# A change to a kernel

A Trainium2 kernel in raw Bass. Each change is traced through the code before it is run; then its result is given, and at the end why.

## The inputs

From the reference program:

~~~python
D_MODEL = 2048
BATCH = 1
SEQ = 512
DEPTH = 1
MEM_LEN = 256
MIX_W = D_MODEL
LRU_W = MIX_W // 4
LRU_BLOCKS = 4
LRU_CONV = 4
LRU_C = 8.0
ML_W = 3 * MIX_W // 8
ML_HEADS = 4
ML_DH = ML_W // ML_HEADS
ML_QKV_BLOCK = 4
ML_CONV = 4
ML_CHUNK = 128
MO_W = MIX_W - LRU_W - ML_W
MO_HEADS = 6
MO_DH = MO_W // MO_HEADS
MOBA_BLOCK = 256
MOBA_TOPK = 3
MOBA_Q_CHUNK = 16
XA_HEADS = 4
XA_DH = 128
XA_W = XA_HEADS * XA_DH
RMS_EPS = 1e-6
LN_EPS = 1e-5
NEG_INF = -1e30
SPLIT_SIZES = (LRU_W, LRU_W, ML_W, ML_W, ML_W, ML_HEADS, ML_HEADS, MO_W, MO_W, MO_W, MO_W)
IN_COLS = sum(SPLIT_SIZES)
SPLIT_POINTS = tuple(int(v) for v in np.cumsum(SPLIT_SIZES)[:-1])
N_MEM = 256
EPS = 1e-6
NEG = -1e30
POOL_WINDOWS = (2, 4, 8, 16)
POOL_GROUPS = 4
POOL_GW = D_MODEL // 8
POOL_W = POOL_GROUPS * POOL_GW
SWA_CONFIGS = ((128, 1), (512, 4), (2048, 16))
SWA_GROUPS = 3
SWA_HPG = 4
SWA_HEADS = SWA_GROUPS * SWA_HPG
HEAD_DIM = 128
SWA_QKV = SWA_HEADS * HEAD_DIM
BLK = 128
GLA_HEADS = 4
def setup_inputs(seed=0):
    out = dict(first_inputs(seed))
    for name, value in second_inputs(seed + 1).items():
        if name != "x":
            out[name + "_2"] = value
    return out
def setup_inputs(seed=0):
    import zlib
    import numpy as np
    out = dict(_drawn_inputs(seed))
    spreads = {}
    factors = {'lru_ba': 8.0,
     'lru_bx': 8.0,
     'ml_conv_b': 3.846,
     'ml_bi': 8.0,
     'ml_norm_g': 5.972,
     'xa_norm_g': 8.0,
     'mem_norm_g': 8.0,
     'g_mem_2': 8.0,
     'pool_scale_2': 21.849,
     'w_alpha_2': 4.757,
     'b_alpha_2': 8.0,
     'g_gla_2': 8.0,
     'w_br_swa_2': 3.183}
    for name, (base, spread) in spreads.items():
        noise = np.random.default_rng([zlib.crc32(name.encode()), seed]).standard_normal(out[name].shape)
        drawn = base * np.exp(spread * noise) if base else spread * noise
        out[name] = jnp.asarray(drawn.astype(out[name].dtype))
    for name, factor in factors.items():
        out[name] = (out[name] * factor).astype(out[name].dtype)
    return out
~~~

## The kernel

This version passes the check below. Parts that the changes do not touch are left out, as marked.

~~~python
from contextlib import ExitStack
import concourse.bass as bass
from concourse import mybir
ALU = mybir.AluOpType
ACT = mybir.ActivationFunctionType
AX = mybir.AxisListType.X
F32 = mybir.dt.float32
F32R = mybir.dt.float32r
U32 = mybir.dt.uint32
P = 128
T = 512
NT = T // P
D = 2048
KT = D // P
M = 256
# ... lines 16 to 29 left out
GLA_HEADS, GLA_DK, GLA_DV, GLA_CHUNK = 4, 128, 256, 64
# ... lines 31 to 37 left out
PHASES = [("kv", 32, 2), ("lru", 16, 8), ("ml", 36, 18), ("moba", 48, 24), ("wout", 32, 16),
# ... lines 39 to 72 left out
        self.sem, self.names = sem, names.split()
# ... lines 74 to 76 left out
class Chain:
    def __init__(self, eng, sem):
        self.eng, self.sem, self.base, self.n = eng, sem, 0, 0
# ... lines 80 to 83 left out
    def inc(self, ins):
        ins.then_inc(self.sem, 1)
        self.n += 1
    def enter(self, i, per):
        self.before = self.base + self.n
        self.per, self.base, self.n = per, self.before + i * per, 0
# ... lines 90 to 92 left out
def build(nc, a, out, stop=None):
    with ExitStack() as ctx:
        base = (nc.sbuf_base + 63) // 64 * 64
        place = [base]
        def take(size):
            at = place[0]
            place[0] += (size + 63) // 64 * 64
            return at
        def at(name, shape, offset, dt=F32):
            return nc.alloc_sbuf_tensor_at(name, shape, dt, offset=offset)
        def keep(name, shape, dt=F32):
# ... lines 104 to 106 left out
            return at(name, shape, take(n), dt)
        class Region:
            def __init__(self, *stretches):
                self.stretches = [list(s) for s in stretches]
            def __call__(self, name, shape, dt=F32):
# ... lines 112 to 115 left out
                for s in self.stretches:
                    if s[0] + n <= s[1]:
                        s[0] += n
                        return at(name, shape, s[0] - n, dt)
# ... lines 120 to 123 left out
        ht_hi = at("ht_hi", [P, KT, T], ht_hi_at, F32R)
        ht_lo = at("ht_lo", [P, KT, T], ht_lo_at, F32R)
# ... lines 126 to 128 left out
        xy_at = take(KT * T * 4)
        xy = at("xy", [P, KT, T], xy_at)
        kv1_at = take(8192)
        k1, v1 = at("k1", [P, 4, M], kv1_at), at("v1", [P, 4, 2, P], kv1_at + 4096)
        kv2_at = take(8192)
        k2, v2 = at("k2", [P, 4, M], kv2_at), at("v2", [P, 4, 2, P], kv2_at + 4096)
        dist = keep("dist", [P, T])
        ident = keep("ident", [P, P])
# ... lines 137 to 150 left out
        S = [psum(f"s{i}") for i in range(4)]
        TB = [psum("t0"), psum("t1")]
        def sem(name):
            return ctx.enter_context(nc.semaphore(name))
# ... lines 155 to 171 left out
        def wait(eng, ev, name, task=0):
            eng.wait_ge(ev.sem, ev.value(name, task))
        pro = Region((m_at, m_end))
        mem_tok = pro("mem_tok", [P, 4, D])
        x_t = at("x_t", [P, KT, T], m_at)
        stack = [pro(f"stack{i}", [P, P]) for i in range(3)]
        lru_wa, lru_wx = pro("lru_wa", [P, 4, P]), pro("lru_wx", [P, 4, P])
        x_tok = at("x_tok", [P, NT, D], xy_at)
# ... lines 180 to 182 left out
        unread = at("unread", [P, D], kv1_at)
        r_diag = at("r_diag", [P, 8, P], kv2_at)
        x_n = [at(f"x_n{i}", [P, T], kv2_at + 4096 + 2048 * i) for i in range(2)]
# ... lines 186 to 190 left out
        ml = Region((m_at, m_at + 27648), (m_at + 32768, m_end))
        mb = Region((m_at + 27648, m_at + 32768))
        m_up, m_uc = ml("m_up", [P, 3 + T]), ml("m_uc", [P, T])
        m_q, m_k = ml("m_q", [P, 4, T]), ml("m_k", [P, 3, T])
# ... lines 195 to 208 stand in the diff
        a_st = mo("a_st", [P, 12])
        a_strip = mo("a_strip", [P, T])
        nrm = Region((m_at, m_end))
# ... lines 212 to 215 left out
        b_l = [nrm("b_l0", [P, 1024]), at("b_l1", [P, 1024], m_at + 8192)]
# ... lines 217 to 221 left out
        gf_row = at("gf_row", [P, D], m_at)
        lr_at = m_at + 7 * 2048
        lr_raw, lr_w = at("lr_raw", [P, KT, 16], lr_at), at("lr_w", [P, KT * 32 + 96], lr_at + 1024, F32R)
        x3u = at("x3u", [P, NT, T], lr_at + 4096 + 64)
        n_diag = at("n_diag", [P, NT, P], o_at)
        g_vt = at("g_vt", [P, NT, GLA_HEADS * GLA_DV], xy_at)
# ... lines 228 to 239 stand in the diff
        e_th, e_tmp = [mg("e_th0", [P, T]), mg("e_th1", [P, T])], mg("e_tmp", [P, T])
        yh = at("yh", [P, 8, T], m_at, F32R)
        yl = at("yl", [P, 8, T], m_at + 16384, F32R)
        y_f = at("y_f", [P, 8, T], m_at + 16384)
# ... lines 244 to 255 left out
        p_w = at("p_w", [P, 4, 2, 2, P], kv1_at)
# ... lines 257 to 265 left out
        c_l = at("c_l", [P, 1024], kv1_at)
        c_pt = at("c_pt", [P, 2, T], kv1_at + 4096)
        x3t = at("x3t", [P, NT, D], m_at)
        g_row = at("g_row", [P, D], m_at + 32768)
        y_tok = at("y_tok", [P, NT, D], xy_at)
# ... lines 271 to 282 left out
        def need(eng, s, n):
            if ready(n):
                eng.wait_ge(s, n)
# ... lines 286 to 295 left out
        in_ss, in_root, in_rec, in_diag, r_rows, r_mem_kept = [sem(f"in_{n}") for n in "ss root rec diag rows mem_kept".split()]
# ... lines 297 to 301 left out
        mlg_pe, mlg_act, mlg_dve = events("mlg_pe", "gates g"), events("mlg_act", "ln rows gc"), \
            events("mlg_dve", "rows")
        ml_pe = events("ml_pe", "qk0 v0 qk1 v1 qk2 la0 lb0 v2 o0 la1 o1 sa0 sb0 sc0 lb1 num0 o2 sa1 sb1 sc1 num1 "
                       "y0 y1 y2")
        ml_act = events("ml_act", "th0 q0 th1 vt0 q1 th2 vt1 q2 o0 f0 d0 vt2 o1 f1 d1 o2 z0 z1 root z2")
# ... lines 307 to 312 stand in the diff
        gla_yd = events("gla_yd", "y0 y1")
        lr_in, lr_hi, lr_ready, glr_done, glr_kept = [sem(n) for n in "lr_in lr_hi lr_ready glr_done glr_kept".split()]
        gv_done, gv_act, gv_dve = sem("gv_done"), sem("gv_act"), sem("gv_dve")
# ... lines 316 to 326 left out
        ml_gate, ml_conv, ml_var = events("ml_gate", "rows"), sem("ml_conv"), sem("ml_var")
# ... lines 328 to 333 left out
        def m_ew(hh, kt, t, n=1):
# ... lines 335 to 345 left out
        BANKS = [S, [proj[0], proj[1], TB[0], TB[1]]]
        VB = [[TB[0], TB[1], proj[0], proj[1]], S]
        MEM_V, MEM_K, X_BANK = [proj, S[0:2]], [TB, S[2:4]], [proj[0], proj[1], TB[0], TB[1]]
# ... lines 349 to 351 left out
        def gla_kv(c):
            bank = (S[1], S[2], S[3], TB[1])[2 * (c % 2) + c // 4]
# ... lines 354 to 364 left out
        def stack_rows(eng, s, part=slice(None)):
            rows, r = [], 0
            for name, n in STACKS[s]:
                rows.append((name, r, n))
                r += n
            for name, r, n in rows[part]:
# ... lines 371 to 374 left out
        def _(sp):
            def half(b, j, src, n=P, ks=8, off=0, s=None):
                slot = j % RING
                if s is None:
                    need(sp, lo_done, th(b, j) - RING)
# ... lines 380 to 393 left out
            def kv_rows(j):
                need(sp, lo_done, j + 1 - RING)
# ... lines 396 to 429 left out
            for pair in range(ML_PAIRS):
                for u in range(9):
                    c = (C_ML_U, C_ML_O, C_ML_Z)[u // 3] + 384 * pair + P * (u % 3)
                    unit(H4["ml"], 18 * pair + 2 * u, w1, c)
# ... lines 434 to 465 left out
            def merge_loads(name, w_branch, branch):
# ... lines 467 to 469 left out
                def body(b, i, last=False):
                    for t in range(4):
                        if t < 3 or not last:
                            gate(b, 2 + 3 * t, i * 4 + (t + 1))
                        half(b, 4 + 3 * t if t < 3 or not last else 11, w_branch[:, bass.ds((i * 4 + t + 1) * P - P, P)])
# ... lines 475 to 542 left out
        def _(pe):
            def bank_wait(b, q):
                need(pe, bank_free[q % 2], b + q // 2)
            def accumulate(b, j, dst, kts, kk, hi, lo, cols, first, last, fresh=None, done=True, step=1, part=False):
                slot = j % RING
                pe.wait_ge(lo_done, th(b, j))
                for n, kt in enumerate(kts):
# ... lines 550 to 554 left out
                    for m, (w, x) in enumerate(((wh, hi), (wh, lo), (wl, hi))):
                        ins = pe.matmul(dst, w, x[:, kt, c0:c1], start=first and n == 0 and m == 0,
                                        stop=last and n == len(kts) - 1 and m == 2)
# ... lines 558 to 572 left out
            def transposes(dst, srcs):
                for n, src in enumerate(srcs):
                    k, m = src.shape
                    ins = pe.transpose(dst[0:m, n * P:n * P + k], src, ident[0:k, 0:k])
# ... lines 577 to 580 left out
            def params(dst, stacks):
                at_col = 0
                for s in stacks:
                    n = sum(x[1] for x in STACKS[s])
                    ins = pe.transpose(dst[:, at_col:at_col + n], stack[s][0:n, :], ident[0:n, 0:n])
# ... lines 586 to 629 left out
            for n in range(WARM):
                pe.transpose(S[3][:, n % NT * P:n % NT * P + P], ident[:], ident[:])
# ... lines 632 to 681 left out
            qb = Q2["ml"]
            for pr in range(ML_PAIRS):
                def signal(ins, name):
                    assert ml_pe.names.index(name) == order[0], name
                    order[0] += 1
                    ins.then_inc(ml_pe.sem, 1)
                order = [0]
                h0, q0 = 18 * pr, 9 * pr
                def ml_unit(u, behind={}):
                    unit(H4["ml"], h0 + 2 * u, qb, q0 + u, behind=behind)
                def ml_qkv(x):
# ... lines 693 to 701 left out
                    for m, src in enumerate((m_uc[:], m_uc[:], m_up[:, 3:3 + T])):
                        ins = pe.matmul(S[m][:], m_bd[:, m, x, :], src, start=True, stop=True)
                    signal(ins, f"qk{x}")
                def ml_v(x):
# ... lines 706 to 708 left out
                    signal(transposes(TB[0], blocks(m_hf[:, x * T:(x + 1) * T])), f"v{x}")
                def ml_o(x):
# ... lines 711 to 717 left out
                    signal(transposes(TB[(1, 0, 0)[x]], blocks((m_uc, m_up, m_uc)[x][:, 3 * (x % 2):3 * (x % 2) + T])), f"o{x}")
                def ml_rows(hh):
                    h = 2 * pr + hh
                    if hh:
                        wait(pe, ml_act, "d0", pr)
# ... lines 723 to 734 stand in the diff
                    wait(pe, ml_dve, "k2", pr)
                    wait(pe, ml_act, "q2", pr)
                    for name, bank, parts in (("a", (S[0], S[2]), ((0, 0),)), ("b", (S[1], S[3]), ((1, 0), (3, 384))),
                                              ("c", (S[2], TB[1]), ((2, 0),))):
# ... lines 739 to 749 left out
                        signal(ins, f"s{name}{hh}")
                def ml_num(hh):
# ... lines 752 to 756 left out
                    signal(ins, f"num{hh}")
                def ml_y():
                    wait(pe, ml_dve, "hn", pr)
                    for x in range(3):
                        signal(transposes(S[x], [m_hr[:, c, x * P:(x + 1) * P] for c in range(NT)]), f"y{x}")
                ml_unit(0, {} if pr else {2: lambda: lru_gates(LRU_BLOCKS - 1)})
                if pr == 0:
                    wait(pe, ml_gate, "rows")
# ... lines 765 to 776 left out
                if pr == 0:
                    wait(pe, mlg_act, "rows")
                    transposes(TB[1], blocks(m_g)).then_inc(mlg_pe.sem, 1)
# ... lines 780 to 803 left out
            def probs_t(n, l, geo, ts):
                offs = [sum(g[1] for g in geo[:t]) * P for t in range(NT)]
                for t in ts:
# ... lines 807 to 809 left out
                    transposes(TB[t % 2], [l[:, offs[t] + x * P:offs[t] + (x + 1) * P] for x in range(geo[t][1])]
# ... lines 811 to 819 left out
            def v_t(y, v):
                pe.wait_ge(*y)
                transposes(TB[0], blocks(v)).then_inc(att_vt, 1)
            def tok(t):
                return lambda b: t[:, b * P:(b + 1) * P]
            def moba_head(b, qb, i, last=False):
# ... lines 826 to 833 left out
                unit(b, 6, qb, 3, behind={1: moba_scores} if last else {
                    1: moba_scores, 11: lambda: moba_probs(i, (0, 1)), 14: lambda: moba_probs(i, (2, 3))})
                if not last:
# ... lines 837 to 884 left out
            def xa_probs(h, ts):
                n = (A_XA + h) * 4
                for t in ts:
# ... lines 888 to 890 left out
                    transposes(TB[t % 2], [b_l[h % 2][:, (2 * t + blk) * P:(2 * t + blk + 1) * P] for blk in range(2)]
# ... lines 892 to 914 left out
            token_sums(Z_X1 + KT, n_acc, TB[1])
# ... lines 916 to 990 left out
            for blk in range(2):
                for t in range(NT):
                    ins = v_rows(blk, t, [KT - 2, KT - 1])
# ... lines 994 to 1001 stand in the diff
                for p2 in range(4):
                    o = (S[0], TB[0])[p2 // 2]
                    c0 = (p2 % 2) * 256
# ... lines 1005 to 1018 left out
            def gla_scores(i):
                wait(pe, gla_dve, "kk", i)
                transposes(TB[0], blocks(g_kk)).then_inc(gla_pe.sem, 1)
# ... lines 1022 to 1033 left out
            def low_rank():
                pe.wait_ge(lr_ready, 1)
                pe.wait_ge(gv_act, 2)
                narrow(TB[1][:], lr_w, 32, HT_H2).then_inc(glr_done, 1)
            for i in range(GLA_HEADS):
                last = i == GLA_HEADS - 1
# ... lines 1040 to 1043 left out
                else:
                    unit(b, 0, qb, 0, fresh=HT_H2, among=low_rank)
                    pe.wait_ge(gv_dve, 2)
                    pe.wait_ge(glr_kept, 1)
# ... lines 1048 to 1051 left out
                unit(b, 4, qb, 2, among=(lambda: gla_scores(i)) if last else None)
                if last:
# ... lines 1054 to 1058 left out
                if last:
# ... lines 1060 to 1062 left out
            def merge(name, yh0, behind=None):
# ... lines 1064 to 1068 left out
                def four(i, begun=True, last=False):
                    b, qb = i * 3 + b0, i * 4 + q0
                    for t in range(4):
                        if t < 3 or not last:
# ... lines 1073 to 1075 left out
                        if t < 3 or not last:
                            branch(b, 4 + 3 * t, qb, 2 * t + 1, proj[1])
                        else:
                            branch(b, 11, qb, 2 * t + 1, TB[0])
# ... lines 1080 to 1114 left out
            def swa_probs(i, x):
# ... lines 1116 to 1119 left out
                transposes(TB[x % 2], [w_l[:, c:c + P] for c in range(c0, c1, P)]).then_inc(swa_pe.sem, 1)
# ... lines 1121 to 1234 left out
        def _(act):
# ... lines 1236 to 1284 left out
            for kt in range(KT):
# ... lines 1286 to 1296 left out
                if 12 <= kt < 14:
                    act.wait_ge(in_rec, 1)
                    for t in range(4 * kt - 48, 4 * kt - 44):
                        act.activation(r_diag[:, t, :], ident[:], ACT.Copy, scale=r_in[:, t:t + 1]).then_inc(in_diag, 1)
# ... lines 1301 to 1374 left out
            for pr in range(ML_PAIRS):
                order = [0]
                def signal(ins, name):
                    assert ml_act.names.index(name) == order[0], name
                    order[0] += 1
                    ins.then_inc(ml_act.sem, 1)
# ... lines 1381 to 1425 left out
                def ml_far(hh):
                    wait(act, mlg_act, "gc")
                    wait(act, ml_pe, f"la{hh}", pr)
# ... lines 1429 to 1460 left out
                if pr == 0:
                    wait(act, mlg_dve, "rows")
# ... lines 1463 to 1465 left out
                if pr == 0:
                    wait(act, mlg_pe, "g")
                    act.activation(m_gc[:], TB[1][:].rearrange("p (c n) -> p c n", n=P), ACT.Copy).then_inc(mlg_act.sem, 1)
# ... lines 1469 to 1504 left out
            def copies(n, pt, geo):
                for t, (b0, nb) in enumerate(geo):
                    act.wait_ge(att_p, n * 4 + t + 1)
                    act.activation(pt[:, b0:b0 + nb, t * P:(t + 1) * P], TB[t % 2][:, 0:nb * P].rearrange("p (b n) -> p b n", n=P),
# ... lines 1509 to 1512 left out
            def moba_head(b, i, begun, last=False):
# ... lines 1514 to 1522 left out
                act.activation(a_vt[:], TB[0][:], ACT.Copy).then_inc(att_vc, 1)
# ... lines 1524 to 1528 left out
                if last:
# ... lines 1530 to 1589 left out
            def xa_copies(h, ts):
                for t in ts:
                    act.wait_ge(att_p, (A_XA + h) * 4 + t + 1)
                    act.activation(b_pt[:, t * M:(t + 1) * M], TB[t % 2][:, 0:M], ACT.Copy).then_inc(att_c, 1)
# ... lines 1594 to 1601 left out
            act.activation(x_r, TB[1][:, 0:16].rearrange("p (t c) -> p t c", c=4)[:, :, 0], ACT.Sqrt, scale=1.0 / D,
                           bias=eps_rms).then_inc(norm_root, 1)
            act.dma_start(gf_row[:], a["final_norm_g"].rearrange("(o d) -> o d", o=1).to_broadcast([P, D])).then_inc(gf_in, 16)
# ... lines 1605 to 1631 left out
            def x2_square(g, t):
                act.wait_ge(x2_t, 4 * g + t + 1)
                need(act, x2_sq, 4 * g + t)
                act.activation(n_t0[:], S[t][:], ACT.Square, accum_out=n_ss[:, 4 * t + g:4 * t + g + 1]).then_inc(x2_sq, 1)
            def x3_square(g, t):
                act.wait_ge(x3_kept, 4 * g + t + 1)
                need(act, x2_sq3, 4 * g + t)
# ... lines 1639 to 1667 left out
            act.wait_ge(x2_ms, 1)
            act.activation(small[:, 40:48], small[:, 40:48], ACT.Sqrt).then_inc(x2_root, 1)
            act.wait_ge(lr_in, 16)
# ... lines 1671 to 1678 stand in the diff
            def v_kept(blk):
                for t in range(2):
                    act.wait_ge(gv_done, 4 * blk + t + 1)
                    act.activation(g_vt[:, t, blk * T:blk * T + T], VB[blk][t][:], ACT.Copy, scale=r_h2[:, t:t + 1]
                                   ).then_inc(gv_act, 1)
            for k in range(KT):
                ahead(H4["gv"], k + 2, 1)
                if k == KT - 2:
# ... lines 1687 to 1692 stand in the diff
                b0, q0 = H4[name], Q2[name]
                def gate(b, j, q, n, t):
                    unit_in(b, j + 1)
                    need(act, bank_free[1], q)
# ... lines 1697 to 1699 left out
                def four(i, last=False):
                    b = i * 3 + b0
                    for t in range(4):
                        if t < 3 or not last:
# ... lines 1704 to 1719 left out
            def gla_root(i):
                wait(act, gla_pe, "o", i)
                for p2 in range(4):
                    o = (S[0], TB[0])[p2 // 2][:, (p2 % 2) * 256:(p2 % 2) * 256 + 256]
# ... lines 1724 to 1729 left out
            def gla_kkt(i):
                wait(act, gla_pe, "kk", i)
                act.activation(g_kkt[:], TB[0][:].rearrange("p (c n) -> p c n", n=P), ACT.Copy).then_inc(gla_kkt_done, 1)
            def gla_logs(i):
                act.wait_ge(gla_zp, i + 1)
# ... lines 1735 to 1740 left out
            def gla_exps(i):
                act.wait_ge(gla_bc, i + 1)
                link.inc(act.activation(g_e[:], g_b[:], ACT.Exp, scale=1.0 / 16))
                link.inc(act.activation(g_y[:], g_b[:], ACT.Exp, scale=-1.0 / 16))
                link.inc(act.activation(g_x[:], g_x[:], ACT.Exp, scale=1.0 / 16))
                act.activation(g_dec[i % 2], g_b[:].rearrange("p (c n) -> p c n", n=64)[:, :, 63], ACT.Exp,
                               scale=1.0 / 16).then_inc(gla_ex, 1)
            for i in range(GLA_HEADS):
                last = i == GLA_HEADS - 1
# ... lines 1750 to 1759 left out
                else:
                    ahead(b, 2)
# ... lines 1762 to 1767 stand in the diff
                else:
                    gla_gate(i, 0)
# ... lines 1770 to 1772 left out
                if not last:
# ... lines 1774 to 1815 left out
            def swa_copy(i, x):
                wait(act, swa_pe, f"p{x}", i)
                c0, c1 = SWA_SETS[x]
                act.activation(w_pt[:, x % 2, 0:c1 - c0], TB[x % 2][:, 0:c1 - c0], ACT.Copy).then_inc(swa_act.sem, 1)
# ... lines 1820 to 1823 left out
            def swa_head(b, i, before):
                for g in range(SWA_GROUPS + 1):
# ... lines 1826 to 1843 left out
                    act.activation(w_vt[:, g, :], TB[0][:], ACT.Copy).then_inc(att_vc, 1)
# ... lines 1845 to 1880 left out
            def merge_sm_gate(b, qb, i, t, x):
                unit_in(b, 5 * t + 1 + 2 * x)
                need(act, bank_free[x], qb + 2 * t)
# ... lines 1884 to 1938 left out
            act.dma_start(g_row[:], a["g_post_2"][0:1, :].to_broadcast([P, D])).then_inc(g_row_in, 16)
            def y2_squares(fb, t):
                need(act, y2_act, 4 * fb + t)
# ... lines 1942 to 1965 left out
            link(act.activation(y_v, eps_rms.to_broadcast([P, 4]), ACT.Sqrt))
# ... lines 1967 to 1970 left out
        def _(dve):
            link = Chain(dve, dve_chain)
            MUL, ADD, SUB, MAX, MIN = ALU.mult, ALU.add, ALU.subtract, ALU.max, ALU.min
# ... lines 1974 to 1990 left out
            def mem_low(k):
                dve.wait_ge(mem_hi, k + 1)
                dve.scalar_tensor_tensor(ht_lo[:, k, 0:M], S[k % 2][:, 0:M], col("mem_norm_g", k),
                                         ht_hi[:, k, 0:M].bitcast(F32), MUL, SUB).then_inc(mem_ready[0], 1)
            def mem_both(k):
# ... lines 1996 to 1998 left out
                dve.scalar_tensor_tensor(ht_lo[:, k, M:T], src, col("g_mem", k), ht_hi[:, k, M:T].bitcast(F32), MUL, SUB
# ... lines 2000 to 2024 left out
            def mem_keys(x):
                for b, bank in enumerate(MEM_K[x]):
                    rows = r_mem[:, M * x:M * x + M].rearrange("p (o n) -> p o n", o=1).to_broadcast([P, 2, M])
                    ins = dve.tensor_tensor((k1, k2)[x][:, 2 * b:2 * b + 2, :], bank[:].rearrange("p (h n) -> p h n", n=M),
                                            rows, MUL)
# ... lines 2030 to 2041 left out
            def low(t, base, ht0, k):
                dve.wait_ge(norm_hi, ht0 + k + 1)
                dve.wait_ge(norm_t, base + k + 1)
                dve.tensor_tensor(ht_lo[:, k, :], t[k % 2][:], ht_hi[:, k, :].bitcast(F32), SUB).then_inc(ht_ready, 1)
# ... lines 2046 to 2065 left out
            link.inc(dve.memset(mlg_w[:, KT * 16:].bitcast(F32), 0.0))
# ... lines 2067 to 2082 left out
            def lru_back(qb, i):
# ... lines 2084 to 2087 left out
                link.inc(dve.tensor_scalar(l_a[:], l_q[:], -1.0, 1.0, MUL, ADD))
                dve.scalar_tensor_tensor(l_s[:], l_q[:], 2.0, l_q[:], SUB, MUL).then_inc(lru_dve.sem, 1)
# ... lines 2090 to 2096 left out
            lru_front(H4["lru"], Q2["lru"], 0)
            dve.wait_ge(mlg_hi, 1)
            hi8 = mlg_w[:, 0:KT * 16].rearrange("p (k n) -> p k n", n=16)
# ... lines 2100 to 2105 stand in the diff
            link(dve.tensor_scalar(mask4, block_of, 0.0, None, ALU.is_le))
            link(dve.scalar_tensor_tensor(mask4, block_of, -3.0, mask4, ALU.is_ge, MUL))
            def ml_blocks(pr):
                for m in range(3):
                    for x in range(3):
                        src = m_wd[:, m, 3 * pr + x:3 * pr + x + 1, :].to_broadcast([P, 32, 4])
                        link.inc(dve.tensor_tensor(m_bd[:, m, x, :].rearrange("p (b o) -> p b o", o=4), src, mask4, MUL))
# ... lines 2113 to 2122 left out
            dve.tensor_copy(gate_rows[0:16, :], S[3][0:16, :]).then_inc(ml_gate.sem, 1)
            lru_back(LRU_BLOCKS - 1 + Q2["lru"], LRU_BLOCKS - 1)
            wait(dve, lru_dve, "y", LRU_BLOCKS - 1)
            phase_end()
            link.inc(dve.memset(m_q[64:P, 1, :], 0.0))
# ... lines 2128 to 2133 stand in the diff
                order = [0]
                def signal(ins, name):
                    assert ml_dve.names.index(name) == order[0], name
                    order[0] += 1
                    ins.then_inc(ml_dve.sem, 1)
# ... lines 2139 to 2142 left out
                def ml_conv_silu(x):
# ... lines 2144 to 2148 left out
                    conv(m_uc[:], m_up, lambda j: par[:, PARAM["ml_conv_w"] + 6 * j + k:PARAM["ml_conv_w"] + 6 * j + k + 1],
                         col("ml_conv_b", k)).then_inc(ml_conv, 1)
                    wait(dve, ml_act, f"th{x}", pr)
                    signal(dve.scalar_tensor_tensor(m_uc[:], m_hf[:, x * T:(x + 1) * T], 1.0, m_uc[:], ADD, MUL), f"uc{x}")
                def ml_kv(x):
                    wait(dve, ml_pe, f"qk{x}", pr)
                    signal(dve.tensor_scalar(m_k[:, x, :], S[1][:], 0.5 * ML_DH ** -0.5, None, MUL), f"k{x}")
                    signal(dve.tensor_copy(m_hf[:, x * T:(x + 1) * T], S[2][:]), f"v{x}")
                def ml_ot(x):
                    wait(dve, ml_pe, f"o{x}", pr)
                    t0 = four(TB[(1, 0, 0)[x]][:])
                    if x == 0:
                        ins = dve.tensor_scalar(m_h[:, :, 0, 0:P], t0, 1.0, 0.5, ADD, MUL)
                    elif x == 1:
                        link.inc(dve.tensor_scalar(m_h[:, :, 0, P:ML_DH], t0[:, :, 0:64], 1.0, 0.5, ADD, MUL))
# ... lines 2164 to 2166 left out
                    signal(ins, f"ot{x}")
                def ml_weights(hh):
                    wait(dve, ml_act, f"d{hh}", pr)
                    for name, bank, at0, n in (("a", (S[0], S[2]), 0, T), ("b", (S[1], S[3]), T, T),
                                               ("c", (S[2], TB[1]), 2 * T, T // 2)):
                        wait(dve, ml_pe, f"s{name}{hh}", pr)
                        e = m_e[hh][:, at0:at0 + n]
                        signal(dve.tensor_tensor(e, bank[hh][:, 0:n], e, MUL), f"e{name}{hh}")
                def ml_heads(hh):
# ... lines 2176 to 2180 left out
                    for x in range(2):
                        ins = dve.scalar_tensor_tensor(dd[:, 2 * x:2 * x + 2], dens[x], -1.0, m_gc[:, 2 * x:2 * x + 2, k0],
                                                       MUL, MAX)
                        if x == 0:
                            link.inc(ins)
                    link(ins)
                    for x in range(2):
                        ins = dve.tensor_tensor(dd[:, 2 * x:2 * x + 2], dd[:, 2 * x:2 * x + 2], dens[x], MAX)
                        if x == 0:
                            link.inc(ins)
                    link(ins)
                    link(dve.reciprocal(dd, dd))
                    for t in range(NT):
                        h = m_h[:, t, hh, :]
                        ins = dve.scalar_tensor_tensor(h, m_out(hh, t)[:, 0:ML_DH], dd[:, t:t + 1], h, MUL, MUL)
                        if t < NT - 1:
                            link.inc(ins)
                    signal(ins, f"h{hh}")
                def ml_spread(hh):
                    wait(dve, ml_dve, f"h{hh}", pr)
                    dve.wait_ge(dve_chain, link.base + link.n)
                    for t in range(NT):
                        ins = dve.bn_stats(m_sm[:, 6 * t:6 * t + 6], m_h[:, t, hh, :])
                        if t < NT - 1:
                            link.inc(ins)
                    link(ins)
                    for t in range(NT):
                        ins = dve.bn_aggr(m_mv[:, 2 * t + hh, :], m_sm[:, 6 * t:6 * t + 6])
                        if t < NT - 1:
                            link.inc(ins)
# ... lines 2211 to 2219 left out
                if pr == 0:
                    wait(dve, mlg_act, "ln")
                    link(dve.scalar_tensor_tensor(r_f[0:4, :], r_f[0:4, :], 0.0, r_b[0:4, :], MIN, SUB))
                    for c in range(NT):
                        cc = slice(c * P, (c + 1) * P)
                        link(dve.tensor_tensor_scan(r_b[0:4, cc], ones[0:4, :], r_f[0:4, cc],
                                                    r_b[0:4, c * P - 1:c * P] if c else 0.0, MUL, ADD))
                    link(dve.tensor_tensor(m_g[0:4, :], r_ig[0:4, :], r_b[0:4, :], SUB))
# ... lines 2228 to 2233 stand in the diff
                wait(dve, ml_pe, "v2", pr)
                ml_ot(0)
                ml_ot(1)
# ... lines 2237 to 2250 left out
                for k in range(8):
                    h = m_h[:, k // 2, k % 2, :]
                    ins = dve.tensor_scalar(h, h, m_mv[:, k, 0:1], rs[:, k:k + 1], SUB, MUL)
                    if k < 7:
                        link.inc(ins)
                signal(ins, "hn")
                ml_z(2)
                for x in range(3):
# ... lines 2259 to 2263 left out
                    if x < 2:
                        link.inc(ins)
                signal(ins, "y")
# ... lines 2267 to 2311 left out
            def lows(x, ht0, scale, tiles=range(KT)):
                for k in tiles:
                    dve.wait_ge(norm_hi, ht0 + k + 1)
                    hi = ht_hi[:, k, :].bitcast(F32)
                    if scale is None:
                        ins = dve.tensor_tensor(ht_lo[:, k, :], x[:, k, :], hi, SUB)
                    else:
                        ins = dve.scalar_tensor_tensor(ht_lo[:, k, :], x[:, k, :], scale, hi, MUL, SUB)
# ... lines 2320 to 2337 left out
            def x1_lows(ks):
                for k in ks:
                    dve.wait_ge(norm_hi, HT_X1 + k + 1)
                    dve.scalar_tensor_tensor(ht_lo[:, k, :], xy[:, k, :], col("xa_norm_g", k), ht_hi[:, k, :].bitcast(F32),
                                             MUL, SUB).then_inc(ht_ready, 1)
# ... lines 2343 to 2356 left out
            def rounded(y, hi, lo, y_from):
                dve.wait_ge(yh_hi, y_from)
                dve.tensor_tensor(lo, y, hi.bitcast(F32), SUB).then_inc(yh_ready, 1)
# ... lines 2360 to 2385 left out
            link.inc(dve.memset(lr_w[:, KT * 32:].bitcast(F32), 0.0))
# ... lines 2387 to 2393 left out
            def u_low(k):
                dve.wait_ge(norm_hi, HT_U + k + 1)
                dve.scalar_tensor_tensor(ht_lo[:, k, :], xy[:, k, :], col("g_pre", k), ht_hi[:, k, :].bitcast(F32),
                                         MUL, SUB).then_inc(ht_ready, 1)
# ... lines 2398 to 2420 left out
            for t in range(NT):
                dve.tensor_scalar(n_diag[:, t, :], ident[:], r_h2[:, t:t + 1], None, MUL).then_inc(h2_diag, 1)
            dve.wait_ge(lr_hi, 1)
            hi16 = lr_w[:, 0:KT * 32].rearrange("p (k n) -> p k n", n=32)
            dve.tensor_tensor(hi16[:, :, 16:32], lr_raw[:], hi16[:, :, 0:16].bitcast(F32), SUB).then_inc(lr_ready, 1)
# ... lines 2426 to 2428 left out
            for c in range(1, 4):
                link.inc(dve.tensor_copy(g_mask[:, c, :], gm))
            link.inc(dve.memset(g_at[:], 0.0))
# ... lines 2432 to 2449 left out
                dve.scalar_tensor_tensor(t[k % 2][:], xy[:, k, :], col("g_pre", k), n_rstd[:], MUL, MUL).then_inc(norm_t, 1)
                if k:
                    low(t, KT, HT_H2, k - 1)
# ... lines 2453 to 2459 stand in the diff
                dve.sem_inc(bank_free[x], 1)
            def gla_state(i):
                wait(dve, gla_pe, "kv", i)
# ... lines 2463 to 2471 left out
            def gla_y(i):
# ... lines 2473 to 2475 left out
                for p2 in range(4):
                    o = (S[0], TB[0])[p2 // 2][:, (p2 % 2) * 256:(p2 % 2) * 256 + 256]
                    ins = dve.tensor_scalar(g_o[:, p2, :], o, g_rs[:, p2:p2 + 1], None, MUL)
                    if p2 < 3:
                        link.inc(ins)
                ins.then_inc(gla_dve.sem, 1)
            def gla_tiles(i):
# ... lines 2483 to 2486 left out
                for x in range(2):
                    wait(dve, gla_act, f"hi{x}", i)
                    y = y_f[:, 2 * i + x, :]
                    dve.tensor_tensor(yl[:, 2 * i + x, :], y, yh[:, 2 * i + x, :].bitcast(F32), SUB).then_inc(yh_ready, 1)
            def gla_decay(i):
                dve.wait_ge(gla_ln, i + 1)
                link(dve.scalar_tensor_tensor(g_x[:], g_x[:], 0.0, g_e[:], MIN, SUB))
                for h in range(2):
                    tt = slice(h * 256, h * 256 + 256)
                    link.inc(dve.tensor_tensor_scan(g_b[:, tt], g_keep[:], g_x[:, tt], 0.0, MUL, ADD))
                dve.wait_ge(dve_chain, link.base + link.n)
                b8 = g_b[:].rearrange("p (c n) -> p c n", n=64)
                dve.tensor_tensor(g_x[:].rearrange("p (c n) -> p c n", n=64), b8[:, :, 63:64].to_broadcast([P, 8, 64]),
                                  b8, SUB).then_inc(gla_bc, 1)
            gla_decay(0)
            for i in range(GLA_HEADS):
                last = i == GLA_HEADS - 1
# ... lines 2504 to 2512 left out
                if i:
                    gla_y(i - 1)
                    if last:
# ... lines 2516 to 2521 stand in the diff
                wait(dve, gla_dve, "kt", i)
                dve.sem_inc(bank_free[1], 1)
                dve.sem_inc(gla_dve.sem, 1)
                if last:
# ... lines 2526 to 2528 left out
                wait(dve, gla_pe, "at", i)
                dve.copy_predicated(g_at[:], g_mask[:].bitcast(U32), four(S[0][:])).then_inc(gla_dve.sem, 1)
                if last:
# ... lines 2532 to 2540 left out
            def merged(n, b, qb, t, first, j=None):
# ... lines 2542 to 2544 left out
                src = proj[1] if j is None else TB[0]
# ... lines 2546 to 2567 left out
            link(dve.tensor_tensor(three, far, ident[:].rearrange("p (c i) -> p c i", c=4), MUL))
            link(dve.tensor_reduce(own, apart, AX, ADD))
            link(dve.tensor_scalar(three, far, own, None, SUB))
# ... lines 2571 to 2573 left out
            link(dve.tensor_scalar(t, t, ROUND, 16.0, SUB, MUL))
# ... lines 2575 to 2577 left out
            link(dve.tensor_copy(apart.rearrange("p (s c t) -> p s c t", s=8, c=4), ident[:].rearrange("p (c t s) -> p s c t", c=4, t=4)))
            link(dve.tensor_reduce(sums, apart.rearrange("p (n t) -> p n t", t=4), AX, ADD))
            link(dve.tensor_copy(w_fwd[:].rearrange("p (n b) -> p n b", b=4),
                                 sums.rearrange("p (n o) -> p n o", o=1).to_broadcast([P, 32, 4])))
            link(dve.tensor_copy(apart.rearrange("p (c s b) -> p c s b", s=8, c=4), ident[:].rearrange("p (s c b) -> p c s b", c=4, b=4)))
            link(dve.tensor_reduce(sums, apart.rearrange("p (n b) -> p n b", b=4), AX, ADD))
            link(dve.tensor_copy(w_bwd[:].rearrange("p (c t s) -> p c t s", c=4, t=4),
                                 sums.rearrange("p (c o s) -> p c o s", c=4, o=1).to_broadcast([P, 4, 4, 8])))
            link(dve.tensor_reduce(w_mod4, ident[:].rearrange("p (s b) -> p b s", b=4), AX, ADD))
            link(dve.tensor_reduce(w_sel[:, 0:16], ident[:].rearrange("p (n s) -> p n s", s=8), AX, ADD))
# ... lines 2588 to 2597 left out
            def swa_logits(i, g):
                slope = swa_slopes[:, bass.ds(i + 4 * g, 1)]
                if g:
                    wait(dve, swa_pe, f"s{g}", i)
                    lt = w_l[:, SWA_COLS[g]:SWA_COLS[g + 1]].rearrange("p (b m) -> p b m", b=4)
                    strip = (w_strip4, w_strip16)[g - 1][:].rearrange("p (o m) -> p o m", o=1).to_broadcast([P, 4, P])
# ... lines 2604 to 2612 left out
            def swa_shares(i):
                wait(dve, swa_act, "e2", i)
                dve.tensor_tensor(w_spread[:, 0:64].rearrange("p (t n) -> p t n", t=4),
                                  w_far.rearrange("p (o n) -> p o n", o=1).to_broadcast([P, 4, 16]),
                                  w_part8.rearrange("p (t o) -> p t o", o=1).to_broadcast([P, 4, 16]), MUL).then_inc(swa_dve.sem, 1)
                wait(dve, swa_pe, "natural", i)
                sel = w_sel[:].rearrange("p (n b) -> p n b", b=4)
                of4 = w_mod4.rearrange("p (o b) -> p o b", o=1).to_broadcast([P, 16, 4])
# ... lines 2621 to 2623 left out
                top2 = w_top.rearrange("p (o t) -> p o t", o=1).to_broadcast([P, 2, 4])
# ... lines 2625 to 2627 left out
                link(dve.tensor_tensor(w_wt[:, 0:4], w_top, w_near[:, 0:4], SUB))
                dve.tensor_tensor(wt2, top2, nat[:, 0], SUB).then_inc(swa_dve.sem, 1)
                wait(dve, swa_act, "w", i)
                link.inc(dve.tensor_tensor(w_den[:, 0:4], w_near[:, 4:8], w_wt[:, 0:4], MUL))
# ... lines 2632 to 2634 left out
                top3 = w_top.rearrange("p (o t) -> p o t", o=1).to_broadcast([P, 3, 4])
# ... lines 2636 to 2638 left out
                dve.tensor_tensor(w_spread[:, 64:96].rearrange("p (b n) -> p b n", b=4),
                                  w_a[:, 4:12].rearrange("p (o n) -> p o n", o=1).to_broadcast([P, 4, 8]),
                                  w_mod4.rearrange("p (b o) -> p b o", o=1).to_broadcast([P, 4, 8]), MUL).then_inc(swa_dve.sem, 1)
            def swa_classes(i):
                wait(dve, swa_pe, "back", i)
                sel = w_sel[:, 0:32].rearrange("p (n t) -> p n t", t=4)
                of8 = w_part8.rearrange("p (o t) -> p o t", o=1).to_broadcast([P, 8, 4])
# ... lines 2646 to 2811 left out
~~~

## The check

Each version is built for the chip and then run in the instruction-level simulator with its race detector on. The run must end, and the outputs must be finite and agree with the reference within bounds. A version can fail by a data race, a semaphore race, a deadlock, NaN or inf, wrong values, a read of memory that it has not written, or a refusal by the build. The simulator fills memory that was never written with NaN and refuses most reads of bytes that still belong to an earlier tile. The race detector takes semaphore waits and drains, with what follows from them, as order. Queue order serves between TensorE's matmuls and transposes, except in the row-tile case below; on another engine it does not order a compute instruction's write after an earlier compute instruction's read, whatever the distance. It also counts as data races, when nothing orders them, two engines on one PSUM bank and 32-partition quadrant, reads included; two matmuls from different row tiles of one tiling mode into one bank and quadrant; and two Pool instructions in which different Q7 cores both read or both write the same 16 partitions, the cores being counted from each operand's start partition. A wait on an engine's compute instruction covers its earlier compute instructions. Most reads of SBUF or PSUM bytes last written under another tensor's name are refused, padding included.

## Change 1, to the kernel above

~~~diff
--- before.py
+++ after.py
@@ -195,14 +195,16 @@
         m_h = ml("m_h", [P, NT, 2, ML_DH])
         m_e = [at("m_e0", [P, 1280], xy_at + 10 * 2048), ml("m_e1", [P, 1280])]
         m_bd = mb("m_bd", [P, 3, 3, P])
-        m_neg = mb("m_neg", [P, P])
+        m_neg = mb("m_neg", [P, P], F32R)
         m_v = ml("m_v", [P, NT, 2, ML_DH + 1])
         m_sm = ml("m_sm", [P, 72])
+        i_r, r_sel = ml("i_r", [P, P], F32R), ml("r_sel", [P, 4], F32R)
         m_wd, m_bdmask = at("m_wd", [P, 3, 6, 4], xy_at + 7 * 2048), at("m_bdmask", [P, P], xy_at + 8 * 2048)
         mr = Region((xy_at + 10 * 2048, xy_at + 16 * 2048))
         r_ig, r_f, r_b, r_r = [mr(f"r_{n}", [P, T]) for n in "ig f b r".split()]
         m_g, m_gc = mr("m_g", [P, T]), mr("m_gc", [P, NT, P])
-        m_vc = m_uc
+        r_sp = at("r_sp", [P, T], xy_at + 13 * 2048, F32R)
+        r_fh = at("r_fh", [P, T], xy_at + 11 * 2048, F32R)
         mo = Region((m_at, m_end))
         a_v, a_q, a_k, a_vt, a_z = [mo(f"a_{n}", [P, T]) for n in "v q k vt z".split()]
         a_l, a_pt = mo("a_l", [P, 1280]), mo("a_pt", [P, NT, T])
@@ -228,12 +230,12 @@
         gl = Region((kv1_at, kv1_at + 8192), (m_at + 32768, m_end), (xy_at + 16384, xy_at + 32768))
         g_kkt, g_at, g_mask = [gl(f"g_{n}", [P, NT, P]) for n in "kkt at mask".split()]
         g_keep = gl("g_keep", [P, T // 2])
-        g_wh = gl("g_wh", [32, P])
+        g_wh, g_wr = gl("g_wh", [96, P]), gl("g_wr", [96, P], F32R)
         g_st = gl("g_st", [P, 7, GLA_DV])
         g_z = gl("g_z", [P, 2, T])
         g_o = at("g_o", [P, NT, GLA_DV], gl.stretches[2][0])
         g_kt, g_kk, g_x, g_b, g_e, g_y, g_qt = [gl(f"g_{n}", [P, T]) for n in "kt kk x b e y qt".split()]
-        g_lr = gl("g_lr", [32, T])
+        g_lr = gl("g_lr", [96, T], F32R)
         g_dec = [small[:, 20:28], small[:, 28:36]]
         g_sq, g_rs = small[:, 36:40], small[:, 44:48]
         mg = Region((m_at + 32768, m_end))
@@ -307,6 +309,7 @@
         ml_dve = events("ml_dve", "uc0 k0 v0 uc1 k1 v1 uc2 k2 v2 ot0 ot1 ea0 eb0 ec0 h0 ot2 ea1 eb1 ec1 h1 hn y")
         gla_pe = events("gla_pe", "kk at kv o ot")
         gla_wh, gla_zp, gla_ln, gla_bc, gla_ex = [sem(f"gla_{n}") for n in "wh zp ln bc ex".split()]
+        gla_w_hi, gla_w_split, mlg_split = sem("gla_w_hi"), sem("gla_w_split"), sem("mlg_split")
         gla_act = events("gla_act", "z0 z1 sq root hi0 hi1")
         gla_kkt_done, gla_qt = sem("gla_kkt_done"), sem("gla_qt")
         gla_dve = events("gla_dve", "kt kk at st o")
@@ -723,12 +726,12 @@
                     elif pr:
                         wait(pe, ml_dve, "h1", pr - 1)
                     else:
-                        wait(pe, ml_gate, "rows")
-                    signal(pe.matmul(S[3][:], ident[0:4, h:h + 1].to_broadcast([4, P]), r_r[0:4, :],
+                        pe.wait_ge(mlg_split, 1)
+                    signal(pe.matmul(S[3][:], r_sel[0:36, h:h + 1].to_broadcast([36, P]), r_sp[0:36, :],
                                      start=True, stop=True), f"la{hh}")
                 def ml_mask(hh):
                     wait(pe, ml_act, f"f{hh}", pr)
-                    signal(pe.matmul(S[3][:].rearrange("p (c n) -> p c n", n=P), ident[:],
+                    signal(pe.matmul(S[3][:].rearrange("p (c n) -> p c n", n=P), i_r[:],
                                      m_neg[:].rearrange("p (c n) -> p c n", c=1).to_broadcast([P, NT, P]),
                                      start=False, stop=True, skip_group_check=True), f"lb{hh}")
                 def ml_scores(hh):
@@ -994,8 +997,8 @@
                     if blk == 0 or t < NT - 1:
                         ins.then_inc(gv_done, 1)
             def gla_z(i):
-                pe.wait_ge(gla_wh, 32 * i + 32)
-                pe.matmul(S[3][:], g_wh[:], g_lr[:], start=True, stop=True).then_inc(gla_zp, 1)
+                pe.wait_ge(gla_w_split, i + 1)
+                pe.matmul(S[3][:], g_wr[:], g_lr[:], start=True, stop=True).then_inc(gla_zp, 1)
             def gla_o(i):
                 wait(pe, gla_dve, "st", i)
                 v = g_vt[:, :, i * GLA_DV:(i + 1) * GLA_DV]
@@ -1671,8 +1674,12 @@
             act.activation(lr_w[:, 0:KT * 32].rearrange("p (k n) -> p k n", n=32)[:, :, 0:16], lr_raw[:], ACT.Copy
                            ).then_inc(lr_hi, 1)
             def wh_load(i):
-                for r in range(2):
+                need(act, gla_w_split, i)
+                for r in range(6):
                     act.dma_start(g_wh[16 * r:16 * r + 16, :], a["w_alpha_2"][0][:, i * P:(i + 1) * P]).then_inc(gla_wh, 16)
+            def wh_high(i):
+                act.wait_ge(gla_wh, 96 * i + 96)
+                act.activation(g_wr[:], g_wh[:], ACT.Copy).then_inc(gla_w_hi, 1)
             wh_load(0)
             act.wait_ge(r_pe, 1)
             act.activation(n_rstd[:], S[3][:], ACT.Copy).then_inc(r_kept, 1)
@@ -1687,6 +1694,7 @@
                     v_kept(0)
                 act.wait_ge(norm_t, KT + k + 1)
                 act.activation(ht_hi[:, k, :], nt["t"][k % 2][:], ACT.Copy).then_inc(norm_hi, 1)
+            wh_high(0)
             v_kept(1)
             act.wait_ge(x3_out, 64)
             def merge(name, branch, parts=("first", "rest")):
@@ -1762,6 +1770,8 @@
                     gla_logs(0)
                     gla_exps(0)
                     ahead(b, 4)
+                if not last:
+                    wh_high(i + 1)
                 if last:
                     gla_kkt(i)
                     gla_gate(i, 0)
@@ -2100,6 +2110,7 @@
             dve.tensor_tensor(hi8[:, :, 8:16], mlg_raw[:], hi8[:, :, 0:8].bitcast(F32), SUB).then_inc(mlg_ready, 1)
             link.inc(dve.tensor_tensor(gate_sel[0:16, :], ident[0:16, 0:8], ident[0:16, 8:16], ADD))
             link.inc(dve.memset(m_g[:], 0.0))
+            link.inc(dve.memset(r_sp[0:36, :].bitcast(F32), 0.0))
             link.inc(dve.tensor_scalar(m_neg[:], dist[:, T - P:T], 0.0, -1e30, ALU.is_lt, MUL))
             block_of = dist[:, T - P:T].rearrange("p (b o) -> p b o", o=4)[:, :, 0:1].to_broadcast([P, 32, 4])
             mask4 = m_bdmask[:].rearrange("p (b o) -> p b o", o=4)
@@ -2128,6 +2139,8 @@
             link.inc(dve.memset(m_q[0:64, 2, :], 0.0))
             link.inc(dve.memset(m_up[:, 0:3], 0.0))
             link.inc(dve.memset(m_v[:, :, :, ML_DH:ML_DH + 1], 1.0))
+            link.inc(dve.tensor_copy(i_r[:], ident[:]))
+            link.inc(dve.tensor_tensor(r_sel[0:36, :], ident[0:36, 0:4], ident[0:36, 32:36], ADD))
             dve.wait_ge(dve_chain, link.base + link.n)
             hb, qb = H4["ml"], Q2["ml"]
             for pr in range(ML_PAIRS):
@@ -2228,6 +2241,10 @@
                     link(dve.tensor_tensor_scan(r_r[0:4, :], m_g[0:4, :], m_g[0:4, :], 0.0, MAX, MAX))
                     link(dve.tensor_scalar(r_r[0:4, :], r_r[0:4, :], -1.0, None, MUL))
                     dve.tensor_tensor(r_ig[0:4, :], r_r[0:4, :], r_b[0:4, :], SUB).then_inc(mlg_dve.sem, 1)
+                    link(dve.tensor_copy(r_fh[0:4, :], r_r[0:4, :]))
+                    dve.wait_ge(mlg_dve.sem, 1)
+                    link(dve.tensor_tensor(r_sp[32:36, :], r_r[0:4, :], r_fh[0:4, :].bitcast(F32), SUB))
+                    dve.tensor_copy(r_sp[0:4, :], r_fh[0:4, :].bitcast(F32)).then_inc(mlg_split, 1)
                 ml_kv(1)
                 ml_conv_silu(2)
                 ml_kv(2)
@@ -2453,7 +2470,14 @@
             low(t, KT, HT_H2, KT - 1)
             v_kept(1)
             dve.wait_ge(glr_done, 1)
-            dve.tensor_copy(g_lr[:], TB[1][0:32, :]).then_inc(glr_kept, 1)
+            link.inc(dve.tensor_copy(g_lr[0:32, :], TB[1][0:32, :]))
+            link(dve.tensor_copy(g_lr[64:96, :], TB[1][0:32, :]))
+            dve.tensor_tensor(g_lr[32:64, :], TB[1][0:32, :], g_lr[0:32, :].bitcast(F32), SUB).then_inc(glr_kept, 1)
+            def w_split(i):
+                dve.wait_ge(gla_w_hi, i + 1)
+                need(dve, gla_zp, i)
+                dve.tensor_tensor(g_wr[64:96, :], g_wh[64:96, :], g_wr[64:96, :].bitcast(F32), SUB).then_inc(gla_w_split, 1)
+            w_split(0)
             def gla_gate(i, x):
                 wait(dve, gla_act, f"z{x}", i)
                 link(dve.scalar_tensor_tensor(g_z[:, x, :], g_z[:, x, :], 1.0, proj[x][:], ADD, MUL))
@@ -2516,6 +2540,8 @@
                         wait(dve, gla_pe, "ot", i - 1)
                     else:
                         gla_tiles(i - 1)
+                if not last:
+                    w_split(i + 1)
                 unit_in(b, 3)
                 dve.tensor_tensor(g_kt[:], proj[1][:], g_y[:], MUL).then_inc(gla_dve.sem, 1)
                 link(dve.tensor_tensor(g_kk[:], proj[1][:], g_x[:], MUL))
~~~

### Trace

1. Hunks in order.
- `m_neg` becomes F32R; new `i_r`, `r_sel` in `ml`; `r_sp`, `r_fh` placed in `xy`; `m_vc` removed.
- `g_wh` grows to 96 partitions, new `g_wr`, `g_lr` becomes [96, T] F32R.
- Semaphores `gla_w_hi`, `gla_w_split`, `mlg_split`.
- PE `ml_rows` waits on `mlg_split`, contracts 36 rows into `S[3]`; `ml_mask` uses `i_r`.
- PE `gla_z` waits on `gla_w_split`, reads `g_wr`.
- ScalarE `wh_load` issues six DMAs; new `wh_high`, called at 0 and `i + 1`.
- VectorE clears `r_sp`, fills `i_r`, `r_sel`, splits `r_r`.
- VectorE writes `g_lr` in three parts; new `w_split`.

2. Space. First `gl` stretch, 8192 bytes: three tiles 6144, `g_keep` 1024, `g_wh` 512, `g_wr` 512, total 8192. The test `s[0] + n <= s[1]` holds with equality. No later tile of 2048 or more could have used that gap, so later addresses stay. First `ml` stretch, 27648, rounding to 64: 2112 + 2048 + 8192 + 6144 + 6144 = 24640; `m_e1` and `m_v` go to the second stretch; `m_sm` 320, `i_r` 512, `r_sel` 64 give 25536, which fits. No printed line uses `m_vc`.

3. Aliases. `mr` gives `r_ig` tile 10, `r_f` 11, `r_b` 12, `r_r` 13, `m_g` 14. So `r_sp` is `r_r` and `r_fh` is `r_f`. Does PE read bytes under a foreign name? Writes to tile 13 in order: `memset(r_sp[0:36])`, `r_r[0:4]` twice, `r_sp[32:36]`, `r_sp[0:4]`. At the read of `r_sp[0:36]`, rows 0:4 come from the last copy, 4:32 from the memset, 32:36 from the subtraction, all under `r_sp`. The memset is counted by `link.inc` and `dve.wait_ge(dve_chain, link.base + link.n)` stands before the pair loop. The placement of `gate_rows`, `mlg_w` and the LRU buffers is left out; no printed buffer of that phase other than `r_r` lies on tile 13.

4. Writes after reads on VectorE. `r_fh` overwrites `r_f`, last read by the scans, each inside `link(...)`, which this trace reads as increment plus wait (lines 80 to 83 and 90 to 92 are left out; `link(ins)` before dependent reads supports that use). The final copy overwrites `r_r`, which has three readers: the `r_ig` subtraction, covered by `dve.wait_ge(mlg_dve.sem, 1)`; the `r_fh` copy and the low-part subtraction, both linked. ScalarE's work after `mlg_dve` "rows" (1463 to 1465) is left out. `m_e0` spans 5120 bytes from tile 10 and so covers `r_fh`; `ml_far` waits for `la0`, which follows `mlg_split`, raised by the last reader of `r_fh`.

5. PE's mLSTM reads. The removed wait on `ml_gate` "rows" remains at line 764. `pe.wait_ge(mlg_split, 1)` names a compute instruction later than the writers of `r_sel`, `i_r` and `m_neg`, and a wait on an engine's compute instruction covers its earlier compute instructions. Heads 1 to 3 come later in the PE stream. Cycle? `mlg_split` sits directly behind `mlg_dve` "rows", which PE's transposes already needed through `mlg_act` "rows", and beyond it needs only VectorE's own chain. No new loop forms.

6. Values. `r_sel[p, h]` is 1 at p = h and p = 32 + h, so each output row is high plus low of `r_r[h]`. `i_r` and the mask hold 0, 1 and about -1e30, which rounding leaves harmless. For GLA, `g_wr` rows 0:64 hold Wh four times and rows 64:96 Wl twice; `g_lr` holds high, low, high of the 32 rows. The product is Wh·(high + low) + Wl·high over both 16-row halves, the three-term form of `accumulate`.

7. Operands. Every two-SBUF-input instruction starts both inputs on one partition (0, or 64 in `w_split`), so the quadrant hang in the Trainium skill, "VectorE: DVE Perf Modes", has no trigger. Outputs start at 0, 32, 64. The `g_lr[32:64]` instruction has one PSUM input, the allowed number. The three new matmuls pair float32r with float32r, 128 columns, 512 fp32 outputs, one bank, row tile at partition 0. The DMAs go F32 to F32, no cast on the ScalarE queue. On a broadcast float32r stationary operand with 36 rows the Trainium skill does not say; this stays an open risk.

8. `g_lr` and `TB[1]`. The subtraction reads `g_lr[0:32]`, written two instructions before; `link.inc` then `link(...)` waits for both copies. `glr_kept` moves to the third and last reader of `TB[1]`, so PE's `wait_ge(glr_kept, 1)` still guards both the bank and the data.

9. The weight ring, by head.
- i = 0: `gla_wh` reaches 96; `wh_high(0)` waits 96, `gla_w_hi` = 1; `w_split(0)` gives `gla_w_split` = 1; `gla_z(0)` gives `gla_zp` = 1.
- i = 1: load needs split ≥ 1; wait 192; `w_split(1)` needs hi ≥ 2, zp ≥ 1; PE needs split ≥ 2.
- i = 3: need 3, wait 384, hi ≥ 4, split ≥ 4; `if not last` stops further calls.
Six DMAs share `gla_wh`. The Trainium skill, "DMA: Bandwidth & Descriptors", warns that partial counts mix; here the wait is the full total, and the next six are issued only after split, which follows that wait. The reload of `g_wh` follows both readers, since split follows `gla_w_hi`.

10. Can `wh_high(i + 1)` overwrite `g_wr` under `gla_z(i)`? It waits only on the DMAs. For i = 0, `gla_logs(0)` stands before it with `act.wait_ge(gla_zp, 1)`, which closes it. For i = 1, 2 the calls of `gla_logs` and `wh_load` are left out. One printed fact bears on it: the old `gla_z(i)` read `g_wh`, so `wh_load(i + 1)` needed an order after `gla_z(i)`, that call is untouched, and `wh_high(i + 1)` waits for those DMAs. The order carries over.

11. New waits as a cycle? `wh_high(0)` needs only DMAs issued earlier, and precedes nothing that it depends on. `w_split(i + 1)` stands before `unit_in(b, 3)` on VectorE and needs ScalarE past `ahead(b, 4)` at i = 0. A hang would need `ahead(b, 4)` to depend on VectorE's work from `unit_in(b, 3)` on. `RING`, `ahead` and `unit_in` are left out; the printed loader waits `lo_done` at `th(b, j) - RING`, several halves back if the ring is deep. The printed lines show no cycle.

12. Weighing. No printed line yields a fault. Open points are the cycle of step 11 and another user of tile 11 or 13, which rest on unseen lines, and a refusal of the 36-row broadcast operand, on which the skill does not say. The riskiest new accesses are the in-place rewrite of `r_r` as `r_sp`, closed by `dve.wait_ge(mlg_dve.sem, 1)` and the links, and the rewrite of `g_wr`, closed by `act.wait_ge(gla_zp, i + 1)`. The version is expected to pass.

Verdict before the run: it passes the check (chance of passing: 66 in 100).

### Result

The version passed the check. It also gave the right result on a Trainium2 chip.

## Why change 1 passed

A near version failed with a data race:

~~~text
PsumBankConflict: PSUM bank conflict (core 0): PE WRITE(s3) and the earlier PE WRITE(s3) both use PSUM bank 5, partitions 0-31, and nothing orders them: the earlier instruction is PE instruction #1378 and engine PE is only synchronized with PE instructions through #1315. PSUM collision: two Tensor Engine matmuls from different row tiles (stationary operands at SBUF partitions 32 and 64, tiling mode 32x128) write the same PSUM bank quadrant (partitions 0-127 and 0-127) without ordering. The PE array runs different row tiles of one tiling mode concurrently; on trn2 this is NRT error 1004 (PSUM_COLLISION) at 4 or more fp32 columns per matmul and silently wrong sums at 1-2 columns.
[cut]
~~~

From that version to this one (the hunks that bear on the fault; one other is left out):

~~~diff
--- before.py
+++ after.py
@@ -727,8 +727,7 @@
                         wait(pe, ml_dve, "h1", pr - 1)
                     else:
-                        pe.wait_ge(mlg_split, 2)
-                    pe.matmul(S[3][:], i_r[32:36, 32 + h:33 + h].to_broadcast([4, P]), r_sp[32:36, :], start=True, stop=False)
-                    signal(pe.matmul(S[3][:], i_r[64:68, 64 + h:65 + h].to_broadcast([4, P]), r_sp[64:68, :],
-                                     start=False, stop=True), f"la{hh}")
+                        pe.wait_ge(mlg_split, 1)
+                    signal(pe.matmul(S[3][:], r_sel[0:36, h:h + 1].to_broadcast([36, P]), r_sp[0:36, :],
+                                     start=True, stop=True), f"la{hh}")
                 def ml_mask(hh):
                     wait(pe, ml_act, f"f{hh}", pr)
@@ -2112,4 +2111,5 @@
             link.inc(dve.tensor_tensor(gate_sel[0:16, :], ident[0:16, 0:8], ident[0:16, 8:16], ADD))
             link.inc(dve.memset(m_g[:], 0.0))
+            link.inc(dve.memset(r_sp[0:36, :].bitcast(F32), 0.0))
             link.inc(dve.tensor_scalar(m_neg[:], dist[:, T - P:T], 0.0, -1e30, ALU.is_lt, MUL))
             block_of = dist[:, T - P:T].rearrange("p (b o) -> p b o", o=4)[:, :, 0:1].to_broadcast([P, 32, 4])
@@ -2141,4 +2141,5 @@
             link.inc(dve.memset(m_v[:, :, :, ML_DH:ML_DH + 1], 1.0))
             link.inc(dve.tensor_copy(i_r[:], ident[:]))
+            link.inc(dve.tensor_tensor(r_sel[0:36, :], ident[0:36, 0:4], ident[0:36, 32:36], ADD))
             dve.wait_ge(dve_chain, link.base + link.n)
             hb, qb = H4["ml"], Q2["ml"]
@@ -2242,6 +2243,7 @@
                     dve.tensor_tensor(r_ig[0:4, :], r_r[0:4, :], r_b[0:4, :], SUB).then_inc(mlg_dve.sem, 1)
                     link(dve.tensor_copy(r_fh[0:4, :], r_r[0:4, :]))
-                    dve.tensor_copy(r_sp[32:36, :], r_fh[0:4, :].bitcast(F32)).then_inc(mlg_split, 1)
-                    dve.tensor_tensor(r_sp[64:68, :], r_r[0:4, :], r_fh[0:4, :].bitcast(F32), SUB).then_inc(mlg_split, 1)
+                    dve.wait_ge(mlg_dve.sem, 1)
+                    link(dve.tensor_tensor(r_sp[32:36, :], r_r[0:4, :], r_fh[0:4, :].bitcast(F32), SUB))
+                    dve.tensor_copy(r_sp[0:4, :], r_fh[0:4, :].bitcast(F32)).then_inc(mlg_split, 1)
                 ml_kv(1)
                 ml_conv_silu(2)
~~~

The delicate place is the sum of the high and low parts of `r_r` into `S[3]` in `ml_rows`. This version does it in one matmul, `pe.matmul(S[3][:], r_sel[0:36, h:h + 1].to_broadcast([36, P]), r_sp[0:36, :], start=True, stop=True)`, with both operands starting at partition 0. `r_sel` is 1 at rows h and 32 + h, the high part lies in `r_sp[0:4]`, the low part in `r_sp[32:36]`, and `memset(r_sp[0:36, :].bitcast(F32), 0.0)` defines the 28 rows between.

The near version used two matmuls, with stationary operands `i_r[32:36, ...]` and `i_r[64:68, ...]`, both writing `S[3][:]` with no wait between them. The message names stationary operands at partitions 32 and 64, tiling mode 32x128, two writes of `s3`, which matches those two lines.

The rule: queue order does not order matmuls of different row tiles of one tiling mode into one bank and quadrant. The message states it, and the Trainium skill, "PSUM — Partial Sum Buffer", agrees: error 1004 from 4 fp32 columns up; these write 512.

The single matmul has no such partner. The `ml_mask` matmul into the same bank also starts at partition 0 and stands behind `wait(pe, ml_act, f"f{hh}", pr)`, an event whose signalling line is left out; the printed start of ScalarE's `ml_far` waits on `la{hh}`. Moving the high part onto rows 0:4 overwrites `r_r`; `dve.wait_ge(mlg_dve.sem, 1)` and the two `link(...)` calls order its three readers first.

The trace in hindsight. The forecast was right. Steps 3, 4 and 7 decided it: the names on tile 13, the ordered overwrite of `r_r`, and "row tile at partition 0", though step 7 never said what that placement avoids. Step 7's "new" is loose wording, since the three matmuls existed and only changed operands and waits. Step 9's "wait 384" and step 2's 8192 and 25536 recount correctly. Steps 4, 8, 10 and 11 rested on left-out lines (`link`, `ahead`, `unit_in`, the calls of `wh_load` and `gla_logs`). The result settles them: no cycle, no race on `g_wr`, and the 36-row broadcast operand built and gave right values on the chip.

To carry over. When a sum is split over several matmuls into one PSUM bank and quadrant, compare the start partitions of their stationary operands: different row tiles of one tiling mode need a wait or an explicit drain between them, while one matmul over stacked rows needs the gap rows written first.
